# A change to a kernel

A Trainium2 kernel in Tile. Each change is traced through the code before it is run; then its result is given, and at the end why.

## The inputs

From the reference program:

~~~python
D_MODEL = 2048
BATCH = 1
SEQ = 256
DEPTH = 2
N_MIXERS = 4
HEAD_DIM = 128
N_HEADS = D_MODEL // HEAD_DIM
N_KV_HEADS = 4
GROUP = N_HEADS // N_KV_HEADS
INNER = N_HEADS * HEAD_DIM
KV_WIDTH = N_KV_HEADS * HEAD_DIM
IDX_HEADS = 16
IDX_DIM = 64
DSA_TOPK = 256
MOBA_BLOCK = 256
MOBA_TOPK = 3
RET_HEADS = 8
RET_QK_DIM = D_MODEL // RET_HEADS
RET_V_DIM = 2 * RET_QK_DIM
RET_INNER = RET_HEADS * RET_V_DIM
RET_CHUNK = 128
Q_BLOCK = 128
ROPE_THETA = 10000.0
EPS = 1e-6
NEG = -1e30
A_WIDTHS = (INNER, KV_WIDTH, KV_WIDTH, INNER, IDX_HEADS * IDX_DIM, IDX_DIM, IDX_HEADS)
B_WIDTHS = (INNER, KV_WIDTH, KV_WIDTH, INNER)
C_WIDTHS = (RET_HEADS * RET_QK_DIM, RET_HEADS * RET_QK_DIM, RET_INNER, RET_INNER)
D_WIDTHS = (INNER, INNER, INNER, INNER, N_HEADS)
DEPTH_2 = 1
NSA_HEADS = 8
NSA_KV_HEADS = 2
NSA_GROUP = NSA_HEADS // NSA_KV_HEADS
NSA_DIM = NSA_HEADS * HEAD_DIM
NSA_KV_DIM = NSA_KV_HEADS * HEAD_DIM
CMP_BLOCK = 32
CMP_STRIDE = 16
SEL_BLOCK = 64
SEL_TOPK = 16
def setup_inputs(seed=0):
    out = dict(first_inputs(seed))
    for name, value in second_inputs(seed + 1).items():
        if name != "x":
            out[name + "_2"] = value
    return out
def setup_inputs(seed=0):
    import zlib
    import numpy as np
    out = dict(_drawn_inputs(seed))
    spreads = {}
    factors = {'a_norm': 2.769,
     'a_q_norm': 8.0,
     'a_k_norm': 8.0,
     'b_norm': 8.0,
     'b_q_norm': 8.0,
     'b_k_norm': 8.0,
     'norm1_w_2': 17.15,
     'dn_norm_w_2': 60.224,
     'cmp_pe_k_2': 200.0,
     'cmp_pe_v_2': 200.0,
     'norm2_w_2': 31.648,
     'norm_f_w_2': 21.952,
     'cmp_w1_k_2': 14.158,
     'cmp_w2_k_2': 14.779,
     'cmp_w1_v_2': 4.279,
     'cmp_w2_v_2': 3.425}
    for name, (base, spread) in spreads.items():
        noise = np.random.default_rng([zlib.crc32(name.encode()), seed]).standard_normal(out[name].shape)
        drawn = base * np.exp(spread * noise) if base else spread * noise
        out[name] = __import__('jax').numpy.asarray(drawn.astype(out[name].dtype))
    for name, factor in factors.items():
        out[name] = (out[name] * factor).astype(out[name].dtype)
    return out
~~~

## The kernel

This version passes the check below. Parts that the changes do not touch are left out, as marked.

~~~python
import math
from collections import deque
from contextlib import ExitStack
import numpy as np
import concourse.bass as bass
import concourse.tile as tile
from concourse import mybir
from concourse._compat import with_exitstack
F32 = mybir.dt.float32
F32R = mybir.dt.float32r
AF = mybir.ActivationFunctionType
ALU = mybir.AluOpType
AX = mybir.AxisListType
P = 128
T = 256
D = 2048
EPS = 1e-6
NEG = -1e30
SCALE = 128.0 ** -0.5
D_FF = 5632
class Kern:
    def __init__(self, ctx, tc, d, out, stop=None):
        self.tc, self.nc, self.d, self.out, self.stop = tc, tc.nc, d, out, stop
        self.sb = ctx.enter_context(tc.tile_pool(name="sb", bufs=1))
        self.dr = ctx.enter_context(tc.tile_pool(name="dr", bufs=1, space=bass.MemoryType.DRAM))
        self.parked = self.dr.tile([T, D], F32, name="parked")
        self.ps = ctx.enter_context(tc.tile_pool(name="ps", bufs=1, space=bass.MemoryType.PSUM))
        self.bg = {}
        self.rate = {"a": 0.7}
        self.credit = {}
        self.later = []
        self.flip = False
        self.finished = set()
    def w2(self, name, dt=F32):
        return self.sb.tile([P, 512], dt, tag="w2", bufs=28, name=name)
    def ev(self, name, dt=F32):
        return self.sb.tile([P, 512], dt, tag="ev", bufs=8, name=name)
    def slot(self, name, dt=F32):
        self.flip = not self.flip
        return self.sb.tile([P, 2, 512], dt, tag="hi" if self.flip else "lo", bufs=8, name=name)
    def pair(self, name, dt=F32):
        b = self.slot(name, dt)
        return [b[:, 0], b[:, 1]]
    def small(self, n, name):
        if n <= 8:
            return self.sb.tile([P, n], F32, tag="small", bufs=64, name=name)
        return self.sb.tile([P, n], F32, tag="mid", bufs=6, name=name)
    def bank(self, name):
        return self.ps.tile([P, 512], F32, tag="at", bufs=4, name=name)
    def junk(self):
        return self.sb.tile([P, 512], mybir.dt.bfloat16, tag="junk", bufs=1, name="junk")
    def start(self, name, gen, chain="a"):
        self.bg.setdefault(chain, deque()).append((name, gen))
    def defer(self, n, fn):
        self.later.append([n, fn])
    def flush(self, until=lambda: False):
        while self.later and not until():
            self.later.pop(0)[1]()
    def step(self, chain):
        q = self.bg[chain]
        name, gen = q[0]
        try:
            next(gen)
        except StopIteration:
            q.popleft()
            self.finished.add(name)
    def tick(self):
        due = [e for e in self.later if e[0] <= 0]
        self.later = [e for e in self.later if e[0] > 0]
        for e in self.later:
            e[0] -= 1
        for _, fn in due:
            fn()
        for c in list(self.bg):
            if not self.bg[c]:
                continue
            self.credit[c] = self.credit.get(c, 0.0) + self.rate.get(c, 1.0)
            while self.credit[c] >= 1.0 and self.bg[c]:
                self.credit[c] -= 1.0
                self.step(c)
    def need(self, name):
        self.flush()
        while name not in self.finished:
            chain = next(c for c in self.bg if any(n == name for n, _ in self.bg[c]))
            self.step(chain)
            self.flush()
    @staticmethod
    def ready(*conds):
        while not all(c() for c in conds):
            yield
    def gemm(self, xT, W, c0, n, evac, ng=4, split=False, flip=False):
        nc = self.nc
        pt = [self.ps.tile([P, 512], F32, tag="mm", bufs=4, name="mm") for _ in range(2)]
        for g in range(ng):
            self.flush(lambda: len(xT) > g and xT[g] is not None)
            raw = self.sb.tile([P, 4, n], F32, tag="raw", bufs=3, name="raw")
            src = W[g * 512:(g + 1) * 512, c0:c0 + n].rearrange("(c p) n -> p c n", p=P)
            if split and g == 0:
                nc.sync.dma_start(raw[:, :2], src[:, :2])
                nc.sync.dma_start(raw[:, 2:], src[:, 2:])
            else:
                nc.sync.dma_start(raw, src)
            hi, lo = xT[g]
            for h in range(2):
                wh = self.sb.tile([P, 2, n], F32R, tag="wh", bufs=3, name="wh")
                wl = self.sb.tile([P, 2, n], F32R, tag="wl", bufs=3, name="wl")
                nc.scalar.copy(wh, raw[:, 2 * h:2 * h + 2])
                nc.vector.tensor_tensor(wl, raw[:, 2 * h:2 * h + 2], wh.bitcast(F32), ALU.subtract)
                for c in range(2):
                    kc = 2 * h + c
                    first = g == 0 and kc == 0
                    last = g == ng - 1 and kc == 3
                    for m in range(4 if flip else 0):
                        o = pt[m // 2][:, (m % 2) * T:(m % 2 + 1) * T]
                        ms = slice(m * P, (m + 1) * P)
                        nc.tensor.matmul(o, wh[:, c, ms], hi[:, kc], start=first and m % 2 == 0, stop=False)
                        nc.tensor.matmul(o, wh[:, c, ms], lo[:, kc], start=False, stop=False)
                        nc.tensor.matmul(o, wl[:, c, ms], hi[:, kc], start=False, stop=last and m % 2 == 1)
                    for t in range(0 if flip else 2):
                        o = pt[t][:, :n]
                        xh = hi[:, kc, t * P:(t + 1) * P]
                        xl = lo[:, kc, t * P:(t + 1) * P]
                        nc.tensor.matmul(o, xh, wh[:, c], start=first, stop=False)
                        nc.tensor.matmul(o, xh, wl[:, c], start=False, stop=False)
                        nc.tensor.matmul(o, xl, wh[:, c], start=False, stop=last)
                    self.tick()
        for t in range(2):
            evac(t, self.c2(pt[t]) if flip else pt[t][:, :n])
    @staticmethod
    def c2(ap):
        return ap.rearrange("p (c n) -> p c n", c=2)
    def row_of(self, r):
        nc = self.nc
        b = self.bank("row")
        row = self.sb.tile([P, T], F32, tag="row", bufs=2, name="row")
        dg = self.w2("diag")[:, :T]
        for t in range(2):
            ts = slice(t * P, (t + 1) * P)
            nc.vector.tensor_scalar(dg[:, ts], self.ident, r[t], None, ALU.mult)
            nc.tensor.matmul(b[:, ts], self.ones, dg[:, ts], start=True, stop=True)
        nc.scalar.copy(row, b[:, :T])
        return row[:, None, :].to_broadcast([P, 2, T])
    def gemm_by_tile(self, xT, W, c0, n, evac, ng):
        nc = self.nc
        ws = []
        for g in range(ng):
            raw = self.sb.tile([P, 4, n], F32, tag="raw", bufs=3, name="raw")
            nc.sync.dma_start(
                raw, W[g * 512:(g + 1) * 512, c0:c0 + n].rearrange("(c p) n -> p c n", p=P))
            for h in range(2):
                if g == ng - 1 and h == 1:
                    wh = self.sb.tile([P, 2, n], F32R, tag="wh", bufs=3, name="wh")
                    wl = self.sb.tile([P, 2, n], F32R, tag="wl", bufs=3, name="wl")
                else:
                    wh, wl = self.slot("wh2", F32R), self.slot("wl2", F32R)
                nc.scalar.copy(wh, raw[:, 2 * h:2 * h + 2])
                nc.vector.tensor_tensor(wl, raw[:, 2 * h:2 * h + 2], wh.bitcast(F32), ALU.subtract)
                ws.append((wh, wl))
        for t, a, e in ((0, 0, n), (1, 0, n // 2), (1, n // 2, n)):
            o = self.ps.tile([P, 512], F32, tag="mm", bufs=4, name="mm")[:, :e - a]
            ts = slice(t * P, (t + 1) * P)
            for g in range(ng):
                hi, lo = xT[g]
                for c in range(4):
                    wh, wl = (w[:, c % 2, a:e] for w in ws[2 * g + c // 2])
                    nc.tensor.matmul(o, hi[:, c, ts], wh, start=g == 0 and c == 0, stop=False)
                    nc.tensor.matmul(o, hi[:, c, ts], wl, start=False, stop=False)
                    nc.tensor.matmul(o, lo[:, c, ts], wh, start=False,
                                     stop=g == ng - 1 and c == 3)
            evac(t, a, o)
    def new_T(self):
        hi = self.sb.tile([P, 4, T], F32R, tag="hi", bufs=8, name="hi")
        lo = self.sb.tile([P, 4, T], F32R, tag="lo", bufs=8, name="lo")
        return hi, lo
    def to_T(self, src, gain=None, scale=None):
        nc = self.nc
        hi, lo = self.new_T()
        for h in range(2):
            tp = self.bank("tp").rearrange("p (c n) -> p c n", c=2)
            for c in range(2):
                for t in range(2):
                    nc.tensor.transpose(tp[:, c, t * P:(t + 1) * P], src(t, 2 * h + c), self.ident)
            if gain is None:
                sl = slice(2 * h, 2 * h + 2)
                if scale is None:
                    nc.scalar.copy(hi[:, sl], tp)
                    nc.vector.tensor_tensor(lo[:, sl], tp, hi[:, sl].bitcast(F32), ALU.subtract)
                else:
                    nc.scalar.activation(hi[:, sl], tp, AF.Copy, scale=scale)
                    nc.vector.scalar_tensor_tensor(lo[:, sl], tp, scale, hi[:, sl].bitcast(F32),
                                                   ALU.mult, ALU.subtract)
            else:
                for c in range(2):
                    k = 2 * h + c
                    g = gain[:, k:k + 1]
                    nc.scalar.activation(hi[:, k], tp[:, c], AF.Copy, scale=g)
                    nc.vector.scalar_tensor_tensor(lo[:, k], tp[:, c], g, hi[:, k].bitcast(F32),
                                                   ALU.mult, ALU.subtract)
        return hi, lo
    def x_T(self, j, gain):
        return self.to_T(lambda t, c: self.x[t][j][:, c * P:(c + 1) * P],
                         gain=gain[:, 4 * j:4 * j + 4])
    def rsq(self, out, in_, mul, n, eps=EPS):
        g = self.nc.gpsimd
        v = self.small(n, "rsqv")
        g.tensor_scalar(v, in_, mul, eps, ALU.mult, ALU.add)
        g.tensor_tensor(out, v, self.mhalf[:, :n], ALU.pow)
    def square_sum(self, in_, accum, w=512):
        self.nc.scalar.activation(self.junk()[:, :w], in_, AF.Square, accum_out=accum)
    def norm_rstd(self, ss, dst=None):
        if dst is None:
            dst = [[self.small(1, f"rstd{i}{t}") for t in range(2)] for i in range(3)]
        for t in range(2):
            s = self.small(1, "nsum")
            self.nc.vector.tensor_reduce(s, ss[t], AX.X, ALU.add)
            v = dst[0][t]
            self.rsq(v, s, 1.0 / D, 1)
            self.nc.gpsimd.tensor_scalar(dst[1][t], v, 0.5, None, ALU.mult)
            self.nc.gpsimd.tensor_scalar(dst[2][t], v, v, 1.0 / P, ALU.mult, ALU.mult)
        return dst
    def rope4(self, o, x, tC, tS, scal=None, heads=4, hd=128):
        v = self.nc.vector
# ... lines 223 to 228 left out
        if scal is None:
            v.tensor_tensor(o3, x3, Cb, ALU.mult)
        else:
            v.scalar_tensor_tensor(o3, x3, scal, Cb, ALU.mult, ALU.mult)
        for a, b in ((0, half), (half, 0)):
            Sb = tS[:, None, a:a + half].to_broadcast([P, heads, half])
            if scal is None:
                v.tensor_tensor(t3[:, :, a:a + half], x3[:, :, b:b + half], Sb, ALU.mult)
            else:
                v.scalar_tensor_tensor(t3[:, :, a:a + half], x3[:, :, b:b + half], scal, Sb,
                                       ALU.mult, ALU.mult)
        v.tensor_tensor(o, o, t2, ALU.add)
    def trans4(self, src, dst, scale=None, n=4, eng=None):
        nc = self.nc
        b = self.bank("tr")
        for h in range(n):
            nc.tensor.transpose(b[:, h * P:(h + 1) * P], src[:, h * P:(h + 1) * P], self.ident)
        if scale is not None:
            nc.scalar.activation(dst, b[:, :n * P], AF.Copy, scale=scale)
        else:
            nc.scalar.copy(dst, b[:, :n * P])
    def setup(self):
        nc, d, sb = self.nc, self.d, self.sb
        g1 = self.w2("g1")[:, :P]
        nc.sync.dma_start(g1[:16, :], d["a_norm"].rearrange("a (k p) -> (a k) p", p=P))
        self.ident = sb.tile([P, P], F32, name="ident")
        nc.sync.dma_start(self.ident, d["c_ident"])
        self.x = [[self.w2(f"x{t}{j}") for j in range(4)] for t in range(2)]
        self.load_x(0, d["x"][0])
        zero = self.w2("zero")
        nc.vector.memset(zero, 0.0)
        warm = self.bank("warm")
        for _ in range(2):
            nc.tensor.matmul(warm, zero[:, :P], zero, start=True, stop=True)
        self.mhalf = sb.tile([P, 8], F32, name="mhalf")
        nc.vector.memset(self.mhalf, -0.5)
        self.ones = sb.tile([P, P], F32, name="ones")
        nc.vector.memset(self.ones, 1.0)
        self.gT = sb.tile([P, 64], F32, name="gT")
        b = self.bank("gt")
        nc.tensor.transpose(b[:, 0:16], g1[:16, :], self.ident[:16, :16])
        nc.scalar.copy(self.gT[:, 0:16], b[:, 0:16])
    def load_x(self, j, src):
        for t in range(2):
            self.nc.sync.dma_start(self.x[t][j], src[t * P:(t + 1) * P, j * 512:(j + 1) * 512])
    def park_x(self):
        for j in range(4):
            for t in range(2):
                self.nc.gpsimd.dma_start(self.parked[t * P:(t + 1) * P, j * 512:(j + 1) * 512],
                                         self.x[t][j])
    def fetch_x(self):
        self.x = [[self.w2(f"x{t}{j}") for j in range(4)] for t in range(2)]
        for j in range(4):
            self.load_x(j, self.parked)
    def gains(self):
        nc, d = self.nc, self.d
        g1 = self.w2("g1")[:, :P]
        for i, k in enumerate(("b_norm", "norm1_w_2", "norm2_w_2")):
            nc.gpsimd.dma_start(g1[16 * i:16 * i + 16, :], d[k].rearrange("a (k p) -> (a k) p", p=P))
        def post():
            b = self.bank("gt")
            nc.tensor.transpose(b[:, 0:48], g1[:48, :], self.ident[:48, :48])
            nc.vector.tensor_copy(self.gT[:, 16:64], b[:, 0:48])
        self.defer(16, post)
    def gains2(self):
        nc, d, sb = self.nc, self.d, self.sb
# ... lines 295 to 302 left out
        cols = sb.tile([P, 164], F32, name="cols2")
# ... lines 304 to 307 left out
    def tables(self, rope, qn, kn, wait=0):
        nc, sb = self.nc, self.sb
        tabs = sb.tile([P, 2, 2, 2, P], F32, tag="tabs", bufs=1, name="tabs")
        gb = []
        for nm in (qn, kn):
            g = self.w2("gb")[:, :P]
            gb.append(g)
        def load():
            for g, nm in zip(gb, (qn, kn)):
                nc.sync.dma_start(g, self.d[nm].to_broadcast([P, P]))
        self.defer(wait // 2, load)
        def fill():
            for i in range(2):
                for t in range(2):
                    nc.vector.tensor_tensor(tabs[:, i, t, 0], rope[:, t, 0], gb[i], ALU.mult)
                    for a, b in ((0, 64), (64, 0)):
                        nc.vector.tensor_tensor(tabs[:, i, t, 1, a:a + 64], rope[:, t, 1, a:a + 64],
                                                gb[i][:, b:b + 64], ALU.mult)
        self.defer(wait, fill)
        return tabs
    def load_rope(self, name):
        r = self.sb.tile([P, 2, 2, P], F32, tag="rope", bufs=1, name="rope")
        self.nc.gpsimd.dma_start(r, self.d[name])
        return r
    def attn_qprep(self, t, ps, tabs, r, r2, st):
        ssq = self.small(4, "ssq")
        for h in range(4):
# ... lines 335 to 341 left out
        def post():
            self.trans4(q, qT)
            st[t] = (qT, sc)
        self.defer(1, post)
    def pipeline(self, units, stages):
        n = len(stages)
        for i in range(len(units) + n - 1):
            for k in range(n - 1, -1, -1):
                if 0 <= i - k < len(units):
                    stages[k](units[i - k])
            yield
    def attn_group(self, st, kT, v, mask, o):
# ... lines 354 to 357 left out
        def scores(u):
            t, h0, per = u
            qT, sc = st[t]
            S = (t + 1) * P
# ... lines 362 to 374 left out
        def exps(u):
            t, h0, per = u
            S = (t + 1) * P
            for i in range(per):
                nc.scalar.activation(lgs[u][:, i * S:(i + 1) * S], lgs[u][:, i * S:(i + 1) * S],
                                     AF.Exp, bias=nbs[u][:, i:i + 1],
                                     accum_out=sms[t][:, h0 + i:h0 + i + 1])
        def scaled(u):
            t, h0, per = u
            rs = self.small(4, "rs")
            nc.vector.reciprocal(rs[:, :per], sms[t][:, h0:h0 + per])
            lg = lgs[u].rearrange("p (i n) -> p i n", i=per)
            nc.vector.tensor_tensor(lg, lg, rs[:, :per, None].to_broadcast([P, per, (t + 1) * P]),
                                    ALU.mult)
        def flip(u):
            t, h0, per = u
            S = (t + 1) * P
# ... lines 392 to 417 left out
        yield from self.pipeline(units, [scores, exps, scaled, flip, values])
    def kprep(self, t, ps, tabs, r, r2, kTs):
        nc = self.nc
        ssq = self.small(4, "ssk")
# ... lines 422 to 430 left out
        def post():
            b = self.bank("ktr")
            for h in range(4):
                nc.tensor.transpose(b[:, h * P:(h + 1) * P], k[:, h * P:(h + 1) * P], self.ident)
            for i in range(2):
                nc.scalar.copy(kTs[i].rearrange("p (h s) -> p h s", h=2)[:, :, t * P:(t + 1) * P],
                               b.rearrange("p (h s) -> p h s", h=4)[:, 2 * i:2 * i + 2])
        self.defer(1, post)
    def split_into(self, hi, lo, cs, a):
        self.nc.scalar.copy(hi[:, cs], a)
        self.nc.vector.tensor_tensor(lo[:, cs], a, hi[:, cs].bitcast(F32), ALU.subtract)
    def residual_block(self, j, gain, ss, hT, last=False):
        nc = self.nc
        def evac(t, ps):
            xb = self.x[t][j]
            nc.vector.tensor_tensor(xb, ps, xb, ALU.add)
            self.square_sum(xb, ss[t][:, j:j + 1])
            if t == 1:
                self.defer(1, lambda: hT.append(self.x_T(j, gain)))
        return evac
    def attn_layer(self, hT, stats, w_in, w_out, cols, tabs, mask, next_gain):
        nc = self.nc
        r, rh, r2 = stats
        cq, ck, cv, cg = cols
        kTs = [self.w2(f"kT{i}") for i in range(2)]
        vh, vl = ([self.w2(f"v{i}{t}", F32R) for t in range(2)] for i in "hl")
        row = self.row_of(rh)
        self.gemm(hT, w_in, ck, 512, lambda t, ps: self.kprep(t, ps, tabs, r, r2, kTs))
        def evac_v(t, ps):
            nc.scalar.activation(vh[t], ps, AF.Copy, scale=r[t])
            nc.vector.scalar_tensor_tensor(vl[t], ps, r[t], vh[t].bitcast(F32), ALU.mult, ALU.subtract)
        self.gemm(hT, w_in, cv, 512, evac_v)
        os = []
        for g in range(4):
            st = [None, None]
            self.gemm(hT, w_in, cq + 512 * g, 512,
                      lambda t, ps: self.attn_qprep(t, ps, tabs, r, r2, st))
            if g == 0 and mask == "dsa":
                mask = self.dsa_mask
            o = [self.c2(self.ev(f"o{b}")) for b in range(2)]
            os.append(o)
            kT = kTs[g // 2][:, (g % 2) * T:(g % 2 + 1) * T]
            self.start(("attn", id(o)), self.attn_group(
                st, kT, lambda s, i, g=g: (vh, vl)[i][s][:, g * P:(g + 1) * P], mask, o))
        oT = []
        for g in range(4):
            o = os[g]
            def evac(b, ps, o=o):
                if b == 0:
                    self.need(("attn", id(o)))
                    oT.append(self.new_T())
                gt, th = self.c2(self.w2("gt")), self.c2(self.w2("gth"))
                nc.vector.tensor_tensor(gt, ps, row, ALU.mult)
                nc.scalar.activation(th, gt, AF.Tanh)
                nc.vector.scalar_tensor_tensor(th, th, 1.0, gt, ALU.add, ALU.mult)
                nc.vector.tensor_tensor(th, th, o[b], ALU.mult)
                self.split_into(*oT[-1], slice(2 * b, 2 * b + 2), th)
            self.gemm(hT, w_in, cg + 512 * g, 512, evac, flip=True)
        ss = [self.small(4, f"ss{t}") for t in range(2)]
        nT = []
        for j in range(4):
            self.gemm(oT, w_out, 512 * j, 512, self.residual_block(j, next_gain, ss, nT))
        return nT, self.norm_rstd(ss)
    def index_gemm(self, hT, r):
        nc = self.nc
        qi = [[self.w2(f"qi{i}") for i in range(2)] for _ in range(2)]
        misc = [self.sb.tile([P, 80], F32, tag="imisc", bufs=2, name="imisc") for _ in range(2)]
        rope = self.sb.tile([P, 2, 2, 64], F32, tag="rope64", bufs=1, name="rope64")
        def late():
            nc.sync.dma_start(self.causal, self.d["c_causal"])
            nc.sync.dma_start(rope, self.d["c_rope64"])
        self.causal = self.sb.tile([P, 256], F32, name="causal")
        self.defer(16, late)
        for b in range(3):
            def evac(t, ps):
                for dst, lo, hi in ((qi[t][0], 0, 512), (qi[t][1], 512, 1024), (misc[t], 1024, 1104)):
                    a, e = max(lo, b * 368), min(hi, (b + 1) * 368)
                    if a < e:
                        nc.scalar.activation(dst[:, a - lo:e - lo], ps[:, a - b * 368:e - b * 368],
                                             AF.Copy, scale=r[t])
            self.gemm(hT, self.d["a_w_in"][0], 5120 + b * 368, 368, evac, split=b == 0)
        self.dsa_mask = []
        self.start("topk", self.topk(qi, misc, rope))
    def topk(self, qi, misc, rope):
        nc = self.nc
        kiT = self.w2("kiT")[:, :T]
        kd = [self.w2(f"kd{t}")[:, :P] for t in range(2)]
        for t in range(2):
            self.rope4(kd[t][:, :64], misc[t][:, :64], rope[:, t, 0], rope[:, t, 1], heads=1, hd=64)
            nc.vector.tensor_copy(kd[t][:, 64:128], kd[t][:, :64])
            nc.vector.tensor_scalar(misc[t][:, 64:80], misc[t][:, 64:80], 0.25, 0.125,
                                    ALU.mult, ALU.mult)
        yield
# ... lines 524 to 526 left out
        for t in range(2):
            scores.append(self.w2("score")[:, :(t + 1) * P])
        def turn(t, i):
            qr[t, i] = self.w2("qir")
            self.rope4(qr[t, i], qi[t][i], rope[:, t, 0], rope[:, t, 1], heads=8, hd=64)
        def flip(t, i):
            qT[t, i] = self.w2("qiT")
            self.trans4(qr[t, i], qT[t, i])
        def dots(u):
            t, i, pr = u
            S = (t + 1) * P
            b = [self.bank("ib") for _ in range(2)]
            rels[u] = self.w2("rel")
            for e in range(2):
                nc.tensor.matmul(b[e][:, :S], qT[t, i][64 * e:64 * e + 64, pr * P:(pr + 1) * P],
                                 kiT[64 * e:64 * e + 64, :S], start=True, stop=True)
                nc.scalar.activation(rels[u][:, e * T:e * T + S], b[e][:, :S], AF.Relu)
        def weigh(u):
            t, i, pr = u
            S = (t + 1) * P
            for e in range(2):
                h = 8 * i + 2 * pr + e
                nc.vector.scalar_tensor_tensor(scores[t], rels[u][:, e * T:e * T + S],
                                               misc[t][:, 64 + h:65 + h],
                                               scores[t] if h else self.causal[:, 256 - S:],
                                               ALU.mult, ALU.add)
        parts = [(t, i) for t in range(2) for i in range(2)]
# ... lines 554 to 562 left out
        for _ in range(8):
# ... lines 564 to 568 left out
        for t in range(2):
            S = (t + 1) * P
# ... lines 571 to 575 left out
    def dn_small(self, ab):
        nc, d, sb = self.nc, self.d, self.sb
        v = nc.vector
        row = sb.tile([P, 2, 8], F32, name="dnrow")
        nc.gpsimd.dma_start(row[:, 0], d["a_log_2"].to_broadcast([P, 8]))
        nc.gpsimd.dma_start(row[:, 1], d["dt_bias_2"].to_broadcast([P, 8]))
        tl = lambda n: sb.tile([P, 2, 8], F32, tag="dnsm", bufs=12, name=n)
# ... lines 583 to 585 left out
        nc.scalar.activation(u, u, AF.Exp, scale=-1.0)
# ... lines 587 to 595 left out
        self.g = sb.tile([P, 2, 8], F32, name="dng")
        v.scalar_tensor_tensor(self.g, l, -1.0, row[:, 0:1].to_broadcast([P, 2, 8]), ALU.mult, ALU.mult)
        self.beta, self.betah = sb.tile([P, 2, 8], F32, name="beta"), sb.tile([P, 2, 8], F32, name="betah")
# ... lines 599 to 604 left out
        eg = sb.tile([P, 16], F32, name="eg")
        nc.scalar.activation(eg, b[:, 0:16], AF.Exp)
        self.egc, self.edec = eg[:, 0:8], eg[:, 8:16]
    def h4(self, ap):
        return ap.rearrange("p (h d) -> p h d", h=4)
    def bc4(self, ap):
        return ap[:, :, None].to_broadcast([P, 4, P])
    def dn_conv(self, kind, g, raw, st):
        nc, v = self.nc, self.nc.vector
        c0 = {"q": 0, "k": 8, "v": 16}[kind] + 4 * g
        hs = slice(4 * g, 4 * g + 4)
        ys = [self.w2("cv") for _ in range(2)]
        def conv(hh, c):
            ch = c0 + 2 * hh + c
            o, x = ys[hh][:, c * T:(c + 1) * T], raw[hh][:, c]
            nc.scalar.activation(o, x, AF.Copy, scale=self.convw[:, 72 + ch:73 + ch])
            for s in range(1, 4):
                k = (3 - s) * 24 + ch
                v.scalar_tensor_tensor(o[:, s:], x[:, :T - s], self.convw[:, k:k + 1], o[:, s:],
                                       ALU.mult, ALU.add)
        def silu(hh):
            th = self.w2("cth")
            nc.scalar.activation(th, ys[hh], AF.Tanh, scale=0.5)
            v.scalar_tensor_tensor(ys[hh], th, 1.0, ys[hh], ALU.add, ALU.mult)
        def back(t):
            b = self.bank("cvb")
            for h in range(4):
                nc.tensor.transpose(b[:, h * P:(h + 1) * P],
                                    ys[h // 2][:, (h % 2) * T + t * P:(h % 2) * T + (t + 1) * P],
                                    self.ident)
            return b
# ... lines 636 to 684 left out
    def in_pair(self, st, name, t):
        if t == 0:
            st[name, 0], st[name, 1] = self.pair(name)
        return st[name, t]
    def mm4(self, lhs, rhs, name):
        b = self.bank(name)
        for h in range(4):
            s = slice(h * P, (h + 1) * P)
            self.nc.tensor.matmul(b[:, s], lhs[:, s], rhs[:, s], start=True, stop=True)
        return b
    def dn_main(self, g, st, on):
# ... lines 696 to 701 left out
        st32 = lambda n: [self.sb.tile([P, 4, 32], F32, tag="st32", bufs=8, name=n) for _ in ts]
# ... lines 703 to 706 left out
        E = [self.w2("E") for _ in ts]
# ... lines 708 to 714 left out
        LT, AT, Y = [[self.w2(n) for _ in ts] for n in ("LT", "AT", "Y")]
# ... lines 716 to 817 left out
        S = self.w2("S")
        nc.scalar.copy(S, self.mm4(st["kd"], u[0], "SS"))
        yield
        def outp(t):
            b = self.bank("oo")
            for h in range(4):
                s = slice(h * P, (h + 1) * P)
                if t == 1:
                    nc.tensor.matmul(b[:, s], st["qdT"][:, s], S[:, s], start=True, stop=False)
                nc.tensor.matmul(b[:, s], AT[t][:, s], u[t][:, s], start=t == 0, stop=True)
            ss, r = self.small(4, "oss"), self.small(4, "or")
            for h in range(4):
                self.square_sum(b[:, h * P:(h + 1) * P], ss[:, h:h + 1], P)
            self.rsq(r, ss, 1.0 / P, 4)
            v.tensor_tensor(h4(on[t]), h4(b), self.bc4(r), ALU.mult)
# ... lines 833 to 838 left out
    def dn_fin(self, g, on, sz, oT):
        v = self.nc.vector
        for t in range(2):
            v.tensor_tensor(on[t], on[t], sz[t][g], ALU.mult)
        yield
        oT[g] = self.to_T(lambda t, c: on[t][:, c * P:(c + 1) * P], gain=self.dnw)
        yield
    def compress(self, kcT, vcT, kc2, VB):
        nc, d, sb, v = self.nc, self.d, self.sb, self.nc.vector
        yield
        blk = {}
        for kind, src in (("k", kcT), ("v", vcT)):
# ... lines 851 to 898 left out
        xT = self.w2("hxT")[:, :64]
# ... lines 900 to 922 left out
    def nsa_group(self, hk, qT, kT, vs, vw, kc2, VB, gate, oT):
# ... lines 924 to 942 left out
        def cprobs(t):
            c3 = cs[t].rearrange("p (h c) -> p h c", h=4)
            s = self.small(4, "csum")
            v.tensor_reduce(s, c3, AX.X, ALU.add)
            v.reciprocal(s, s)
            v.scalar_tensor_tensor(s, s, self.c_any[:, t:t + 1], gs[t][:, :, 0], ALU.mult, ALU.mult)
            v.tensor_tensor(c3, c3, s[:, :, None].to_broadcast([P, 4, 16]), ALU.mult)
        def cflip(t):
            tb = self.bank("ct")
            nc.tensor.transpose(tb[:64, :P], cs[t], self.ident)
            cT[t] = self.w2("cT")[:, :P]
            nc.scalar.copy(cT[t][:64], tb[:64, :P])
        def scores(u):
            t, h0, per = u
            S = (t + 1) * P
# ... lines 958 to 970 left out
        def exps(u):
            t, h0, per = u
            S = (t + 1) * P
            sm = sms[u] = self.small(4, "nsm")
            for k in range(2 * per):
                nc.scalar.activation(lgs[u][:, k * S:(k + 1) * S], lgs[u][:, k * S:(k + 1) * S], AF.Exp,
                                     bias=nbs[u][:, k:k + 1], accum_out=sm[:, k:k + 1])
        def probs(u):
            t, h0, per = u
            S = (t + 1) * P
            sm = sms[u]
            v.reciprocal(sm[:, :2 * per], sm[:, :2 * per])
            s3 = sm[:, :2 * per].rearrange("p (h b) -> p h b", b=2)
            v.tensor_tensor(s3, s3, gs[t][:, h0:h0 + per, 1:3], ALU.mult)
            for k in range(2 * per):
                v.tensor_scalar(lgs[u][:, k * S:(k + 1) * S], lgs[u][:, k * S:(k + 1) * S],
                                sm[:, k:k + 1], None, ALU.mult)
        def flip(u):
            t, h0, per = u
            if h0 % 2 == 0:
                pTs[t, h0] = [self.slot("npT", F32R) for _ in range(2)]
            tb = self.bank("npt")
            for k in range(4):
                nc.tensor.transpose(tb[:, k * P:(k + 1) * P], lgs[u][:, k * P:(k + 1) * P], self.ident)
            b = tb.rearrange("p (i n) -> p i n", i=per)
            hi, lo = (x[:, h0 % 2:h0 % 2 + per, :512 // per] for x in pTs[t, h0 // 2 * 2])
            nc.scalar.copy(hi, b)
            v.tensor_tensor(lo, b, hi.bitcast(F32), ALU.subtract)
# ... lines 999 to 1024 left out
        dst = self.new_T()
# ... lines 1026 to 1028 left out
    def second(self, hT, stats):
        nc, d, sb, v = self.nc, self.d, self.sb, self.nc.vector
        r, rh, _ = stats
        W = d["w_in_2"][0]
        rope = self.load_rope("c_rope2")
# ... lines 1034 to 1036 left out
        cd = sb.tile([P, 128 * 4 + 8 + 32 + 2], F32, tag="tabs", bufs=1, name="dnc")
# ... lines 1038 to 1045 left out
        ab = sb.tile([P, 2, 16], F32, name="ab")
        def z_part(t, ps, z0):
            n = ps.shape[1]
            g = z0 // 512
            o = sz[t][g][:, z0 - 512 * g:z0 - 512 * g + n]
            nc.scalar.activation(o, ps, AF.Tanh, scale=rh[t])
            v.scalar_tensor_tensor(o, ps, rh[t], o, ALU.mult, ALU.mult)
            v.scalar_tensor_tensor(o, ps, rh[t], o, ALU.mult, ALU.add)
        def ab_evac(t, ps):
            nc.scalar.activation(ab[:, t], ps[:, 248:264], AF.Copy, scale=r[t])
            z_part(t, ps[:, :248], 776)
            if t == 1:
                self.dn_small(ab)
# ... lines 1059 to 1062 left out
        def vpart(vt, t, cs, ps):
            hi, lo = (x[t][:, cs] for x in vt)
            nc.scalar.activation(hi, ps, AF.Copy, scale=r[t])
            v.scalar_tensor_tensor(lo, ps, r[t], hi.bitcast(F32), ALU.mult, ALU.subtract)
        gate = [sb.tile([P, 24], F32, name=f"nsag{t}") for t in range(2)]
        def kpart(t, ps, dsts):
            k = self.w2("k2")[:, :T]
            self.rope4(k, ps, rope[:, t, 0], rope[:, t, 1], scal=r[t], heads=2)
            self.defer(1, lambda: self.tr2(k, dsts, t))
        def evac_c(t, ps):
            kpart(t, ps[:, :T], [kcT[:, h * T:(h + 1) * T] for h in range(2)])
            vv = self.w2("vcr")[:, :T]
            nc.scalar.activation(vv, ps[:, T:], AF.Copy, scale=r[t])
            self.defer(1, lambda: self.tr2(vv, [vcT[:, h * T:(h + 1) * T] for h in range(2)], t))
        def evac_s(t, ps):
            kpart(t, ps[:, :T], [kTs[h][:, 0:T] for h in range(2)])
            vpart(vs, t, slice(0, T), ps[:, T:])
        def evac_w1(t, ps):
            kpart(t, ps[:, :T], [kTs[h][:, T:2 * T] for h in range(2)])
            vpart(vw, t, slice(0, 12), ps[:, T:T + 12])
        def evac_w2(t, ps):
            vpart(vw, t, slice(12, T), ps[:, 0:244])
            nc.scalar.activation(gate[t], ps[:, 244:268], AF.Tanh, scale=rh[t])
            v.tensor_scalar(gate[t], gate[t], 1.0, 0.5, ALU.add, ALU.mult)
        self.gemm(hT, W, 1024, 512, evac_c)
        kc2 = sb.tile([P, 2, 16], F32, name="kc2")
        VB = [self.w2(f"VB{h}") for h in range(2)]
# ... lines 1090 to 1096 left out
            def evac_q(t, ps, qT=qT):
                q, dst = self.w2("q2"), self.w2(f"q2T{t}")
                self.rope4(q, ps, rope[:, t, 0], rope[:, t, 1], scal=r[t])
                def post():
                    self.trans4(q, dst)
                    qT[t] = dst
                self.defer(1, post)
# ... lines 1104 to 1120 left out
        def mgate(m, ps):
            v.tensor_tensor(m, ps, rowh, ALU.mult)
            nc.scalar.activation(m, m, AF.Tanh)
# ... lines 1124 to 1139 left out
        for j in range(4):
            m = [self.c2(self.w2(f"mn{b}")) for b in range(2)]
            self.gemm(hT, W, 6696 + 2048 + 512 * j, 512, lambda b, ps: mgate(m[b], ps), flip=True)
            def evac(b, ps, m=m, j=j):
                if b == 0:
                    mT.append(self.new_T())
                v.scalar_tensor_tensor(m[b], m[b], 1.0, ps, ALU.add, ALU.mult)
                v.tensor_tensor(m[b], m[b], md[j][b], ALU.add)
                hi, lo = (x[:, 2 * b:2 * b + 2] for x in mT[j])
                nc.scalar.activation(hi, m[b], AF.Copy, scale=0.5)
                v.scalar_tensor_tensor(lo, m[b], 0.5, hi.bitcast(F32), ALU.mult, ALU.subtract)
# ... lines 1151 to 1157 left out
        return h2, self.norm_rstd(ss)
    def tr2(self, src, dsts, t):
        nc = self.nc
        b = self.bank("tr2")
        for h in range(2):
            nc.tensor.transpose(b[:, h * P:(h + 1) * P], src[:, h * P:(h + 1) * P], self.ident)
        for h in range(2):
            nc.scalar.copy(dsts[h][:, t * P:(t + 1) * P], b[:, h * P:(h + 1) * P])
    def ffn(self, h2, stats):
        nc, d, v = self.nc, self.d, self.nc.vector
        r, _, _ = stats
# ... lines 1169 to 1173 left out
        for p0, p1 in ((0, 4), (4, 8), (8, 11)):
# ... lines 1175 to 1177 left out
                def evac_g(b, ps):
                    v.tensor_tensor(s[b], ps, row, ALU.mult)
                    nc.scalar.activation(s[b], s[b], AF.Silu)
# ... lines 1181 to 1183 left out
                def evac_u(b, ps):
                    u = self.c2(self.w2("up"))
                    v.tensor_tensor(u, ps, row, ALU.mult)
                    v.tensor_tensor(u, u, s[b], ALU.mult)
                    self.split_into(hi, lo, slice(2 * b, 2 * b + 2), u)
# ... lines 1189 to 1191 left out
            for j in range(3 if tail else 4):
                def evac(t, ps, j=j):
                    xb = self.x[t][j]
                    v.tensor_tensor(xb, ps, xb, ALU.add)
                    if tail:
                        self.square_sum(xb, ss[t][:, j:j + 1])
                        v.tensor_tensor(xb, xb, gb[j], ALU.mult)
                self.gemm(aT, Wd, 512 * j, 512, evac, ng=p1 - p0)
        part = [self.small(1, f"part{t}") for t in range(2)]
        for t in range(2):
            nc.vector.tensor_reduce(part[t], ss[t][:, :3], AX.X, ALU.add)
            v.tensor_scalar(part[t], part[t], 1.0 / D, EPS, ALU.mult, ALU.add)
        def evac_l(t, a, ps):
# ... lines 1205 to 1218 left out
            for j in (3, 0, 2, 1):
# ... lines 1220 to 1222 left out
                elif j < 2:
                    nc.scalar.activation(xb, xb, AF.Copy, scale=r)
                (nc.scalar if t and j < 2 else nc.sync).dma_start(
                    self.out[0, t * P:(t + 1) * P, j * 512:(j + 1) * 512], xb)
        self.gemm_by_tile(aT, Wd, 1536, 512, evac_l, 3)
    def dump_x(self):
        for t in range(2):
            for j in range(4):
                self.nc.sync.dma_start(self.out[0, t * P:(t + 1) * P, j * 512:(j + 1) * 512],
                                       self.x[t][j])
    def run(self):
        nc, d = self.nc, self.d
        self.setup()
        ss = [self.small(4, f"ss{t}") for t in range(2)]
        hT = []
        def first(j):
            hT.append(self.x_T(j, self.gT))
        first(0)
        for j in range(1, 4):
            self.defer(4 * j - 4, lambda j=j: self.load_x(j, d["x"][0]))
            self.defer(4 * j - 3, lambda j=j: first(j))
        stats = [self.small(1, f"st{i}") for i in range(6)]
        stats = (stats[0:2], stats[2:4], stats[4:6])
        def norm():
            for j in range(4):
                for t in range(2):
                    self.square_sum(self.x[t][j], ss[t][:, j:j + 1])
            self.norm_rstd(ss, stats)
        self.defer(14, norm)
        rope = self.sb.tile([P, 2, 2, P], F32, tag="rope", bufs=1, name="rope")
        self.defer(17, lambda: nc.sync.dma_start(rope, d["c_ropeA"]))
        self.defer(18, self.gains)
        tabs = self.tables(rope, "a_q_norm", "a_k_norm", 28)
        self.index_gemm(hT, stats[0])
        hT, stats = self.attn_layer(hT, stats, d["a_w_in"][0], d["a_w_out"][0],
                                    (0, 2048, 2560, 3072), tabs, "dsa", self.gT[:, 16:32])
        if self.stop == "A":
            return self.dump_x()
        tabs = self.tables(rope, "b_q_norm", "b_k_norm")
        hT, stats = self.attn_layer(hT, stats, d["b_w_in"][0], d["b_w_out"][0],
                                    (0, 2048, 2560, 3072), tabs,
                                    [self.causal[:, 128:], self.causal], self.gT[:, 32:48])
        if self.stop == "B":
            return self.dump_x()
        h2, stats = self.second(hT, stats)
        if self.stop == "X2":
            return self.dump_x()
        self.ffn(h2, stats)
_INS = ['x', 'a_norm', 'a_w_in', 'a_q_norm', 'a_k_norm', 'a_w_out', 'b_norm', 'b_w_in', 'b_q_norm',
# ... lines 1272 to 1275 left out
def constants():
# ... lines 1277 to 1281 left out
    c["c_causal"] = m
    def rope(inv, d):
        ang = (np.arange(T, dtype=np.float32)[:, None] * inv[None, :]).astype(np.float64)
        cos, sin = np.cos(ang).astype(np.float32), np.sin(ang).astype(np.float32)
        tab = np.stack([np.concatenate([cos, cos], 1), np.concatenate([-sin, sin], 1)], 1)
        return np.ascontiguousarray(tab.reshape(2, P, 2, d).transpose(1, 0, 2, 3))
    def inv(d):
        return (10000.0 ** (-np.arange(0, d, 2) / d)).astype(np.float32)
    c["c_ropeA"] = rope(inv(128), 128)
    c["c_rope64"] = rope(inv(64), 64)
    c["c_rope2"] = rope(np.float32(1) / (10000.0 ** (np.arange(0, 128, 2) / 128)).astype(np.float32), 128)
    i, j = q[:, None], q[None, :]
    up = (i <= j)
# ... lines 1295 to 1313 left out
        anyv.append(ok.any(1, keepdims=True))
# ... lines 1315 to 1318 left out
def tile_forward(ctx: ExitStack, tc: tile.TileContext, d, out, stop=None):
    Kern(ctx, tc, d, out, stop).run()
def kernel(**inputs):
# ... lines 1322 to 1327 left out
    for name, a in given.items():
        arrays[f"in_{name}_dram"] = a
        d[name] = nc.dram_tensor(f"in_{name}_dram", a.shape, mybir.dt.from_np(a.dtype),
                                 kind="ExternalInput").ap()
    out = nc.dram_tensor("out_0_dram", (1, T, D), F32, kind="ExternalOutput").ap()
# ... lines 1333 to 1337 left out
~~~

## The check

Each version is built for the chip and then run in the instruction-level simulator with its race detector on. The run must end, and the outputs must be finite and agree with the reference within bounds. A version can fail by a data race, a semaphore race, a deadlock, NaN or inf, wrong values, a read of memory that it has not written, or a refusal by the build. The simulator fills memory that was never written with NaN and refuses most reads of bytes that still belong to an earlier tile. Tile gives a tile its slot at its first write; tiles of one tag take their slots in the order in which the code first writes them, while other ready work may be reordered; a deadlock over slots is found when the kernel is built.

## Change 1, to the kernel above

~~~diff
--- before.py
+++ after.py
@@ -126,6 +126,47 @@
                     self.tick()
         for t in range(2):
             evac(t, self.c2(pt[t]) if flip else pt[t][:, :n])
+    def gemm_first(self, xT, W, c0, n, nb, evac):
+        nc = self.nc
+        pts = []
+        for b in range(nb):
+            if b < 2:
+                pts.append([self.ps.tile([P, 512], F32, tag="mm", bufs=4, name="mm") for _ in range(2)])
+            else:
+                pts.append([self.bank("mm2") for _ in range(2)])
+        for g in range(4):
+            self.flush(lambda: len(xT) > g)
+            hi, lo = xT[g]
+            for b in range(nb):
+                raw = self.sb.tile([P, 4, n], F32, tag="raw", bufs=3, name="raw")
+                ca = c0 + b * n
+                src = W[g * 512:(g + 1) * 512, ca:ca + n].rearrange("(c p) n -> p c n", p=P)
+                for h in range(2):
+                    if g == 0 and b == 0:
+                        nc.sync.dma_start(raw[:, 2 * h:2 * h + 2], src[:, 2 * h:2 * h + 2])
+                    elif h == 0:
+                        nc.sync.dma_start(raw, src)
+                for h in range(2):
+                    wh = self.sb.tile([P, 2, n], F32R, tag="wh", bufs=3, name="wh")
+                    wl = self.sb.tile([P, 2, n], F32R, tag="wl", bufs=3, name="wl")
+                    with self.tc.issue_after(self.pin):
+                        nc.scalar.copy(wh, raw[:, 2 * h:2 * h + 2])
+                    nc.vector.tensor_tensor(wl, raw[:, 2 * h:2 * h + 2], wh.bitcast(F32), ALU.subtract)
+                    for c in range(2):
+                        kc = 2 * h + c
+                        first = g == 0 and kc == 0
+                        last = g == 3 and kc == 3
+                        for t in range(2):
+                            o = pts[b][t][:, :n]
+                            xh = hi[:, kc, t * P:(t + 1) * P]
+                            xl = lo[:, kc, t * P:(t + 1) * P]
+                            nc.tensor.matmul(o, xh, wh[:, c], start=first, stop=False)
+                            nc.tensor.matmul(o, xl, wh[:, c], start=False, stop=False)
+                            nc.tensor.matmul(o, xh, wl[:, c], start=False, stop=last)
+                        self.tick()
+                if g == 3:
+                    for t in range(2):
+                        evac(b, t, pts[b][t][:, :n])
     @staticmethod
     def c2(ap):
         return ap.rearrange("p (c n) -> p c n", c=2)
@@ -172,7 +213,7 @@
         hi = self.sb.tile([P, 4, T], F32R, tag="hi", bufs=8, name="hi")
         lo = self.sb.tile([P, 4, T], F32R, tag="lo", bufs=8, name="lo")
         return hi, lo
-    def to_T(self, src, gain=None, scale=None):
+    def to_T(self, src, gain=None, scale=None, pin=False):
         nc = self.nc
         hi, lo = self.new_T()
         for h in range(2):
@@ -193,13 +234,15 @@
                 for c in range(2):
                     k = 2 * h + c
                     g = gain[:, k:k + 1]
-                    nc.scalar.activation(hi[:, k], tp[:, c], AF.Copy, scale=g)
+                    i = nc.scalar.activation(hi[:, k], tp[:, c], AF.Copy, scale=g)
+                    if pin and h == 0:
+                        self.pin = i.ins
                     nc.vector.scalar_tensor_tensor(lo[:, k], tp[:, c], g, hi[:, k].bitcast(F32),
                                                    ALU.mult, ALU.subtract)
         return hi, lo
-    def x_T(self, j, gain):
+    def x_T(self, j, gain, pin=False):
         return self.to_T(lambda t, c: self.x[t][j][:, c * P:(c + 1) * P],
-                         gain=gain[:, 4 * j:4 * j + 4])
+                         gain=gain[:, 4 * j:4 * j + 4], pin=pin)
     def rsq(self, out, in_, mul, n, eps=EPS):
         g = self.nc.gpsimd
         v = self.small(n, "rsqv")
@@ -267,7 +310,7 @@
         self.gT = sb.tile([P, 64], F32, name="gT")
         b = self.bank("gt")
         nc.tensor.transpose(b[:, 0:16], g1[:16, :], self.ident[:16, :16])
-        nc.scalar.copy(self.gT[:, 0:16], b[:, 0:16])
+        self.pin = nc.scalar.copy(self.gT[:, 0:16], b[:, 0:16]).ins
     def load_x(self, j, src):
         for t in range(2):
             self.nc.sync.dma_start(self.x[t][j], src[t * P:(t + 1) * P, j * 512:(j + 1) * 512])
@@ -500,15 +543,14 @@
             nc.sync.dma_start(self.causal, self.d["c_causal"])
             nc.sync.dma_start(rope, self.d["c_rope64"])
         self.causal = self.sb.tile([P, 256], F32, name="causal")
-        self.defer(16, late)
-        for b in range(3):
-            def evac(t, ps):
-                for dst, lo, hi in ((qi[t][0], 0, 512), (qi[t][1], 512, 1024), (misc[t], 1024, 1104)):
-                    a, e = max(lo, b * 368), min(hi, (b + 1) * 368)
-                    if a < e:
-                        nc.scalar.activation(dst[:, a - lo:e - lo], ps[:, a - b * 368:e - b * 368],
-                                             AF.Copy, scale=r[t])
-            self.gemm(hT, self.d["a_w_in"][0], 5120 + b * 368, 368, evac, split=b == 0)
+        self.defer(38, late)
+        def evac(b, t, ps):
+            for dst, lo, hi in ((qi[t][0], 0, 512), (qi[t][1], 512, 1024), (misc[t], 1024, 1104)):
+                a, e = max(lo, b * 368), min(hi, (b + 1) * 368)
+                if a < e:
+                    nc.scalar.activation(dst[:, a - lo:e - lo], ps[:, a - b * 368:e - b * 368],
+                                         AF.Copy, scale=r[t])
+        self.gemm_first(hT, self.d["a_w_in"][0], 5120, 368, 3, evac)
         self.dsa_mask = []
         self.start("topk", self.topk(qi, misc, rope))
     def topk(self, qi, misc, rope):
@@ -1236,11 +1278,11 @@
         ss = [self.small(4, f"ss{t}") for t in range(2)]
         hT = []
         def first(j):
-            hT.append(self.x_T(j, self.gT))
+            hT.append(self.x_T(j, self.gT, pin=j == 0))
         first(0)
         for j in range(1, 4):
-            self.defer(4 * j - 4, lambda j=j: self.load_x(j, d["x"][0]))
-            self.defer(4 * j - 3, lambda j=j: first(j))
+            self.defer(12 * j - 7, lambda j=j: self.load_x(j, d["x"][0]))
+            self.defer(12 * j - 3, lambda j=j: first(j))
         stats = [self.small(1, f"st{i}") for i in range(6)]
         stats = (stats[0:2], stats[2:4], stats[4:6])
         def norm():
@@ -1248,11 +1290,11 @@
                 for t in range(2):
                     self.square_sum(self.x[t][j], ss[t][:, j:j + 1])
             self.norm_rstd(ss, stats)
-        self.defer(14, norm)
+        self.defer(34, norm)
         rope = self.sb.tile([P, 2, 2, P], F32, tag="rope", bufs=1, name="rope")
-        self.defer(17, lambda: nc.sync.dma_start(rope, d["c_ropeA"]))
-        self.defer(18, self.gains)
-        tabs = self.tables(rope, "a_q_norm", "a_k_norm", 28)
+        self.defer(41, lambda: nc.sync.dma_start(rope, d["c_ropeA"]))
+        self.defer(42, self.gains)
+        tabs = self.tables(rope, "a_q_norm", "a_k_norm", 52)
         self.index_gemm(hT, stats[0])
         hT, stats = self.attn_layer(hT, stats, d["a_w_in"][0], d["a_w_out"][0],
                                     (0, 2048, 2560, 3072), tabs, "dsa", self.gT[:, 16:32])
~~~

### Trace

1. Hunks in order.
   - `gemm_first` is new. It uses tags "mm" (4 banks), "at" through `bank("mm2")` (2 tiles), "raw", "wh" and "wl", with `self.pin` and `issue_after`.
   - `to_T`/`x_T` gain `pin`, which stores an instruction.
   - `setup` stores a first `self.pin`.
   - `index_gemm` moves `late` from 16 to 38 and gives `evac` the argument `b`. One `gemm_first` call replaces three `gemm` calls.
   - `run` sets new delays: loads 5/17/29, `first` 9/21/33, norm 34, rope 41, gains 42, tables 52.

2. PSUM budget. "mm" has 4 slots and "at" has 4, one 2 KiB bank each, which makes 8 banks as before. For b=0 and b=1 `pts` takes four "mm" tiles. For b=2 it takes two "at" tiles. Each output is `[:, :368]`, 368 fp32, inside one bank.

3. Does holding two "at" banks starve the transposes?
   - First writes in order: warm, gt, two tp from `first(0)`, then mm2 t=0 and t=1 in the g=0, b=2 block at the matmuls before tick 9.
   - Warm and gt depend only on setup work, so their banks free. The tps free after the hi and lo reads.
   - `first(1)`, `first(2)` and `first(3)` each need two tp banks in turn, while mm2 lives until the g=3, b=2 evac. Two of the four slots remain, and each tp's readers need nothing from mm2.
   - Would strict rotation put the tps of `first(2)` on an mm2 slot? Slots come from a free set. The printed code relies on this too: the x tiles sit in "w2" for whole layers while other w2 tiles turn over.
   - No other "at" user falls inside the 48 ticks, because `topk` starts after them and the gains `post` runs later (step 5).

4. Tick schedule. `tick` takes out the entries with count <= 0, decrements the rest and then runs those taken out, so `defer(n)` fires on tick n+1. Each g gives 3 blocks × 4 = 12 ticks, 48 in all.
   - `load_x(1)` fires on tick 6 and `first(1)` on tick 10; g=1 starts after tick 12.
   - `load_x(2)` on 18 and `first(2)` on 22; g=2 starts after 24.
   - `load_x(3)` on 30 and `first(3)` on 34; g=3 starts after 36.
   - At every g, `len(xT) > g` already holds, so `flush` pops nothing and `xT[g]` exists. Each load precedes its transposes in code order.

5. Are the remaining delayed writes traced before their readers?
   - `norm` fires on tick 35, after x[·][3] is loaded on tick 30. The first evac reading `r[t]` comes after tick 40 (g=3, b=0). `norm_rstd(ss, stats)` writes the very `stats[0]` tiles passed in, so the scales are written.
   - `late` fires on tick 39. `causal` and the 64-wide rope are read only by `topk`, started after tick 48.
   - The gb load (52 // 2 = 26) fires on tick 27, rope on 42 and the table fill on tick 53. The k gemm covers ticks 49 to 64 and its evac calls `kprep` after tick 64, so `tabs` is written first.
   - `gains` fires on tick 43, and its `defer(16, post)` is appended after the decrement loop of that tick, so it fires on 60. It writes `gT[:, 16:64]`, first read by `residual_block`, far later. `gT[:, 0:16]`, used by `first`, comes from setup.

6. Accumulation groups. Six groups are open at once, each in its own bank. `first = g == 0 and kc == 0` puts start on the xh·wh matmul once per bank, and later matmuls carry `start=False`. The Trainium skill's PSUM page says a start clears the written-bits of the whole bank; no two groups share a bank, so none is cleared midway. The stop sits on the last xh·wl at g=3, kc=3. The three products are those of `gemm`, in another order, which only alters rounding.

7. Data movement. For g=0, b=0 both halves of `raw` are loaded separately. For the other blocks the whole `raw` is loaded at h=0. Both halves are therefore written before the copies. Columns are `ca = 5120 + b*368`, ending at 6224. The wh/wl index is c in 0..1 and the hi/lo index is kc in 0..3. The scalar copy to F32R and the vector subtract are the same operand forms as in `gemm`, with the same tags.

8. Evac ranges. b=0 covers 0..368 of qi0. b=1 covers 368..512 of qi0 and 512..736 of qi1, source offset 144. b=2 covers 736..1024 and then misc 0..80, source 288..368. Every element of qi and misc is written once per t.

9. `issue_after(self.pin)`: can the edge point forwards or form a ring?
   - `self.pin` is set in setup and then, in `first(0)`, at h=0, c=1 to the last gain activation of that half. `first(0)` runs before `index_gemm`, so the pin precedes every copy and is a ScalarE instruction, as the copies are.
   - The pin depends on x[0], ident and gT only. None of these waits on wh, raw or mm. The edge needs no semaphore, because one engine's queue runs in order.
   - Later `first(j)` calls pass `pin=False`, so the pin does not move forwards.

10. Can raw/wh/wl rotation lock against the x loads on the sync queue? `load_x(1)` may stand behind raw loads waiting for a slot. Those slots free through copies and subtracts, which wait for wh/wl freed by g=0 matmuls. These need only hT[0], whose x loads were issued in setup. The same holds at g=1 with `load_x(2)` and hT[1]. Raw loads traced before a load belong to groups whose hT is already traced, so the chain always descends.

11. Four "mm" banks stay held until g=3. The b=0 pair is released by the evac after tick 40, which needs only `r`. The next "mm" request is in the k gemm, after all six evacs. No "mm" request arises between.

12. SBUF: no new tag and no larger tile. In "w2" about 8 x tiles, 2 gb, 4 qi and one or two g1 are live here, well below 28. The hi and lo tags hold four each of eight.

13. Weighing. `topk`, `kprep` and `attn_qprep` are partly left out, but their inputs are written in the order found above. The riskiest new access is the pair of "at" banks held across all four groups beside the tp transposes. It closes because `bufs=4` leaves two slots and slots come from the free set. No fault was found, so a pass is forecast, with the remaining doubt in scheduler order and slot release.

Verdict before the run: it passes the check (chance of passing: 88 in 100).

### Result

The version passed the check. It also gave the right result on a Trainium2 chip.

## Why change 1 passed

A near version read memory that it had not written, or went out of bounds:

~~~text
RuntimeError: Attempt to read data for sbuf tensor st0_113 (id: 24) accessed memory that's uninitialized
~~~

From that version to this one:

~~~diff
--- before.py
+++ after.py
@@ -1291,5 +1291,5 @@
                     self.square_sum(self.x[t][j], ss[t][:, j:j + 1])
             self.norm_rstd(ss, stats)
-        self.defer(40, norm)
+        self.defer(34, norm)
         rope = self.sb.tile([P, 2, 2, P], F32, tag="rope", bufs=1, name="rope")
         self.defer(41, lambda: nc.sync.dma_start(rope, d["c_ropeA"]))
~~~

Deferred work is placed in the program when its tick comes, so `norm` must be traced before the first evac that uses its result. `defer(34, norm)` fires on tick 35. In `gemm_first` each group makes 3 × 4 = 12 ticks. In g=3 the first block takes ticks 37 to 40 and then calls `evac(b, t, pts[b][t][:, :n])`, whose `scale=r[t]` reads `stats[0]`. So `st0` is written five ticks before this read. From below, `load_x(3)` fires on tick 30, so `norm` squares a loaded x.

The near version had `defer(40, norm)`. That fires on tick 41, after the evac of b=0 was traced. At that point no instruction yet writes `st0`, so Tile has no earlier writer to order the read behind. The message names `st0_113` as uninitialized. It does not name the reader; likely it is that activation for t=0, the only printed reader of `st0` traced before `norm`.

The kernel before the change was protected by `defer(14, norm)`: tick 15, before the evac after tick 16. The rule comes from the code and the message: a write traced after its reader cannot feed it. The near version on a chip: not run.

The trace in hindsight. The forecast was right. Step 5 decided it: `norm` on tick 35, the first evac reading `r[t]` after tick 40, x loaded on tick 30. Recounted, these hold, as do the ticks 39, 42, 53 and 60. One clause of step 5 is false: `causal` is not read only by `topk`, since `run` also passes `self.causal` as the mask of the second `attn_layer`; that reader comes later still, so the order holds. Step 13 named the held "at" banks as the riskiest access, while the near version broke at the margin closed in step 5. The clean build and run settle that doubt about slot release with two "at" banks held, and the one about the `issue_after` edge. Steps 5 and 13 leave `kprep` and `topk` partly unseen, but the order of their inputs was taken from printed lines.

To carry over. When a change reorders a loop that drives deferred work by ticks, recount for each deferred writer the tick on which it fires and the tick after which its first reader is traced. Here the first reader outside `norm` is the first block's evac in the last group, not the end of the loop.
